# A change to a kernel

A Trainium2 kernel in raw Bass. Each change is traced through the code before it is run; then its result is given, and at the end why.

## The inputs

From the reference program:

~~~python
D_MODEL = 2048
BATCH = 1
SEQ = 128
DEPTH = 2
DEC_BATCH = 1
DEC_SEQ = 128
PAST_LEN = 128
GRID_W = 64
HEAD_DIM = 128
N_HEADS_A = D_MODEL // (2 * HEAD_DIM)
N_HEADS_B = D_MODEL // (2 * HEAD_DIM)
N_KV_B = max(1, N_HEADS_B // 4)
G_B = N_HEADS_B // N_KV_B
NA_ROWS = 8
NA_COLS = 16
WIN_B = 128
BLK = 128
D_RNN = D_MODEL
N_RG_BLOCKS = 16
RG_BLOCK = D_RNN // N_RG_BLOCKS
CONV_W = 4
CONV_PAD_L = 2
RG_C = 8.0
D_FF = 4 * D_MODEL
ROPE_BASE = 10000.0
EPS = 1e-6
NEG = -1e30
N_ATT_LAYERS = (DEPTH + 1) // 2
N_REC_LAYERS = DEPTH // 2
QA_W = N_HEADS_A * HEAD_DIM
QB_W = N_HEADS_B * HEAD_DIM
KVB_W = N_KV_B * HEAD_DIM
D_ATT_IN = 3 * QA_W + QB_W + 2 * KVB_W
D_ATT_OUT = QA_W + QB_W
kernel_name = "hybrid_diffusion_na_swa_rglru_step"
~~~

The reference program's inputs, by name, type and shape:

~~~text
x_prompt: float32 [1, 128, 2048]
x_sample: float32 [1, 128, 2048]
c: float32 [1, 2048]
cache_a_k: float32 [1, 1, 128, 8, 128]
cache_a_v: float32 [1, 1, 128, 8, 128]
cache_b_k: float32 [1, 1, 128, 2, 128]
cache_b_v: float32 [1, 1, 128, 2, 128]
state_rg_fwd: float32 [1, 1, 2048]
state_rg_bwd: float32 [1, 1, 2048]
c_ctx: float32 [2048]
w_ada: float32 [2, 2048, 12288]
b_ada: float32 [2, 12288]
g_pre_mix: float32 [2, 2048]
g_post_mix: float32 [2, 2048]
g_pre_ffn: float32 [2, 2048]
g_post_ffn: float32 [2, 2048]
w_att_in: float32 [1, 2048, 4608]
w_att_out: float32 [1, 2048, 2048]
sink_b: float32 [1, 2, 4]
rpb_a: float32 [1, 8, 15, 31]
w_rec_in: float32 [1, 2048, 4096]
conv_w: float32 [1, 4, 2048]
conv_b: float32 [1, 2048]
w_rg_a: float32 [1, 2, 16, 128, 128]
b_rg_a: float32 [1, 2, 2048]
w_rg_x: float32 [1, 2, 16, 128, 128]
b_rg_x: float32 [1, 2, 2048]
rg_lambda: float32 [1, 2, 2048]
w_rec_out: float32 [1, 2048, 2048]
w_ff1: float32 [2, 2048, 8192]
w_ff2: float32 [2, 8192, 2048]
~~~

## The kernel

This version passes the check below. Parts that the changes do not touch are left out, as marked.

~~~python
import concourse.bass as bass
from concourse import mybir
from contextlib import ExitStack
D = 2048
T = 128
NG = 2
P = 128
KC = D // P
FF = 4 * D
HD = 128
NA = 8
NKV = 2
# ... lines 13 to 16 left out
EPS = 1e-6
SCALE = float(HD) ** -0.5
BLK = 512
QKV_BLOCKS = QKV_W // BLK
TILE = 4
NRAW = 4
NSPLIT = 4
GELU_C = 0.7978845608028654
class Sweep:
    def __init__(self, name, mode, weight, col0, n, tiles, out, blocks=None):
        self.name, self.mode, self.weight, self.col0, self.n, self.tiles, self.out, self.blocks = \
# ... lines 28 to 39 left out
        self.kind, self.p = kind, p
        self.s, self.at, self.t, self.m, self.sum = (of.get(k) for k in ("s", "at", "t", "m", "sum"))
# ... lines 42 to 46 left out
ADA = [(0, b, "cols") for b in (0, 4, 1, 5, 2, 6)] + [(0, 8, "gate"), (0, 3, "cols"), (0, 7, "cols")]
# ... lines 48 to 53 left out
ATT_ADA = (12, 13, 14, 15)
NORM_FILL = {"ff1_0": 20, "rec_in_a": 37, "ff1_1": 44}
# ... lines 56 to 79 left out
def plan(w):
    S = {s.name: s for s in (
# ... lines 82 to 93 left out
    for name, sweep, order in SECTIONS:
        tiles = []
        for kind in order:
# ... lines 97 to 101 left out
                tiles.append(Tile4("D", None, b=ada // TILE))
# ... lines 103 to 122 left out
def hybrid_step(nc, A, out):
# ... lines 124 to 127 left out
    AX = mybir.AxisListType.X
    def tiles_of(w):
        return w.rearrange("(t c p) n -> t p c n", c=TILE, p=P)
    W = {
        "att_in": tiles_of(A["w_att_in"][0]), "att_out": tiles_of(A["w_att_out"][0]),
        "rec_in": tiles_of(A["w_rec_in"][0]), "rec_out": tiles_of(A["w_rec_out"][0]),
        "ff1_0": tiles_of(A["w_ff1"][0]), "ff1_1": tiles_of(A["w_ff1"][1]),
        "ff2_0": tiles_of(A["w_ff2"][0]), "ff2_1": tiles_of(A["w_ff2"][1]),
    }
    W_ada = [tiles_of(A["w_ada"][layer]) for layer in range(2)]
    S, SEC, SEQ = plan(W)
    ctx = ExitStack()
    with ctx:
        def sb(name, shape, dt=fp32):
            return ctx.enter_context(nc.sbuf_tensor(name, shape, dt))
        def sem(name):
            return ctx.enter_context(nc.semaphore(name))
# ... lines 145 to 149 left out
        gate = sb("gate", [P, NG, D])
        R = sb("R", [P, 16384])
# ... lines 152 to 157 left out
        ident = sb("ident", [P, P])
        flip = sb("flip", [P, P])
        sel = sb("sel", [P, 4])
        sel_r = sb("sel_r", [P, 2], fp32r)
        sel_half = sel[:, 0:2]
        vec_a = sb("vec_a", [P, 96])
        vec_r = sb("vec_r", [P, 13 * KC])
        window = sb("window", [P, T])
        rope_cos = sb("rope_cos", [P, 64])
# ... lines 167 to 173 stand in the diff
        hidden = R[:, :].rearrange("p (c t) -> p c t", t=NG * T)
        DIRECT_IN = {
            "hidden_tail": tuple(R[:, o:o + 1024].rearrange("p (a n) -> p a n", a=2) for o in (14336, 15360)),
            "gate": tuple(gate[:, g, 1024:2048].rearrange("p (a n) -> p a n", a=2) for g in range(NG)),
            "hidden_head": tuple(R[:, o:o + 1024].rearrange("p (a n) -> p a n", a=2) for o in (0, 1024)),
# ... lines 179 to 197 left out
        gel = R[:, 9216:10240].rearrange("p (c n) -> p c n", c=4)
        decay = R[:, 10240:12288].rearrange("p (c d n) -> p c d n", c=4, d=2)
        drive = R[:, 12288:14336].rearrange("p (c d n) -> p c d n", c=4, d=2)
        root = R[:, 14336:16384].rearrange("p (c d n) -> p c d n", c=4, d=2)
        diag = R[:, 0:256].rearrange("p (g t) -> p g t", g=NG)
        h_mod = R[:, 256:1280].rearrange("p (s c g t) -> p s c g t", s=2, c=2, g=NG)
# ... lines 204 to 209 stand in the diff
        ssq = small[:, 0:8].rearrange("p (g b) -> p g b", g=NG)
        ssq_x = small[:, 8:12].rearrange("p (g b) -> p g b", g=NG)
        mean = small[:, 12:14]
        rstd = small[:, 14:16]
        half_neg = small[:, 16:18]
        gs = small[:, 18:50].rearrange("p (c g) -> p c g", g=NG)
        mx = small[:, 50:58].rearrange("p (g h) -> p g h", g=NG)
# ... lines 217 to 222 stand in the diff
        ps = [ctx.enter_context(nc.psum_tensor(f"bank{i}", [P, BLK], fp32)) for i in range(8)]
        raw_landed = [[sem(f"raw_landed{i}_{q}") for q in range(2)] for i in range(NRAW)]
        hi_ready = sem("hi_ready")
        lo_ready = sem("lo_ready")
        half_used = sem("half_used")
# ... lines 228 to 230 left out
        g0_done = sem("g0_done")
        chunk_done = sem("chunk_done")
        out_read_act = sem("out_read_act")
        out_read_dve = sem("out_read_dve")
# ... lines 235 to 244 left out
        x_landed = sem("x_landed")
# ... lines 246 to 261 left out
        lam_abs = sem("lam_abs")
        lam_exp = sem("lam_exp")
# ... lines 264 to 269 stand in the diff
        turned = sem("turned")
        mod_ready = sem("mod_ready")
# ... lines 272 to 312 left out
        sums = [T4 for T4 in ms if T4.end and T4.s.mode == "token"]
        ACT_READS, DVE_READS, BANK_OF, BANK_FREED = [], [], [], {}
        act_n = dve_n = 0
        held = {}
        for T4 in (T4 for T4 in ms if T4.end):
# ... lines 318 to 337 left out
        for T4 in SEQ:
# ... lines 339 to 342 left out
        for name, tiles in SEC.items():
            for k, T4 in enumerate(tiles):
                if T4.kind == "D":
                    last = max(x.m for x in tiles[:k] if x.kind == "M")
# ... lines 347 to 365 left out
        def direct_home(b):
            if DIRECT[b][0] != "ff2_0":
                return "hidden_tail"
            return "hidden_head" if b == last_direct("ff2_0") else "gate"
        def ada_rows_of(b):
            return 32 * NG if b in DIRECT else P
        def m0(section):
            return next(T4.m for T4 in SEC[section] if T4.kind == "M")
        def sum_at(section, blk):
# ... lines 375 to 390 stand in the diff
            return False, QB0 + (i - 2) * BLK, KB0 + (i - 2) * HD, VB0 + (i - 2) * HD, NA + i - 2, 1
        def landed(T4, q):
            return raw_landed[T4.p % NRAW][q], 16 * (T4.p // NRAW + 1)
        class Steps:
            def __init__(self, eng, sem):
                self.eng, self.sem, self.n, self.ahead = eng, sem, 0, 0
            def __call__(self, ins):
                self.n += 1
                ins.then_inc(self.sem, 1)
                self.eng.wait_ge(self.sem, self.n + self.ahead)
        @block.sync
        def _(sp):
            def transfer(T4):
# ... lines 404 to 408 left out
                for q in range(2):
                    if T4.p >= NRAW:
                        old = SEQ[T4.p - NRAW]
                        if old.kind == "M":
                            sp.wait_ge(lo_ready, 2 * old.m + q + 1)
                        elif q == 0:
                            sp.wait_ge(ada_used, TILE * old.b + old.a + 1)
                    sp.dma_start(raw[:, T4.p % NRAW, 2 * q:2 * q + 2, :], w[:, 2 * q:2 * q + 2, col:col + BLK])\
                        .then_inc(raw_landed[T4.p % NRAW][q], 16)
            def piece(b, i, n):
                layer, col, _ = ADA[b]
                if i < 2:
                    if DIRECT[b][0] == "ff1_0":
                        sp.wait_ge(pv_done, 4)
# ... lines 423 to 429 stand in the diff
                    sp.wait_ge(piece_used, n - 1)
                sp.dma_start(DIRECT_IN[direct_home(b)][1][:, i % 2, :], W_ada[layer][i // TILE][:, i % TILE, col * BLK:(col + 1) * BLK])\
# ... lines 432 to 434 left out
            sp.dma_start(stage[0:96, 0, :], A["vectors"][0:96, :]).then_inc(vec_a_landed, 16)
            sp.dma_start(ident[:, :], A["ident"]).then_inc(id_landed, 16)
            sp.dma_start(sel[:, :], A["sel"]).then_inc(id_landed, 16)
            for T4 in SEQ:
                transfer(T4)
# ... lines 440 to 446 stand in the diff
        def _(pool):
            def ada_loads(b):
                layer, col, kind = ADA[b]
                if b > 0:
                    pool.wait_ge(ada_freed, b)
                src = A["b_ada"][layer:layer + 1, col * BLK:(col + 1) * BLK]
                pool.dma_start(bias_rows[0:2 * NG, :], src.broadcast_to([2 * NG, BLK])).then_inc(bias_landed, 16)
                if kind == "gate":
                    name, at = ("g_post_ffn", col - 20) if col >= 20 else ("g_post_mix", col - 8)
                    pool.wait_ge(ada_fin, b)
                    src = A[name][layer:layer + 1, at * BLK:(at + 1) * BLK]
                    pool.dma_start(gain_rows[:, :], src.broadcast_to([P, BLK])).then_inc(gain_landed, 16)
            def ada_loads_of(section):
# ... lines 460 to 473 stand in the diff
            pool.dma_start(x[:, 0, :], A["x_prompt"][0]).then_inc(x_landed, 16)
            pool.dma_start(x[:, 1, :], A["x_sample"][0]).then_inc(x_landed, 16)
# ... lines 476 to 480 left out
            def load_rpb(quad):
                to = biases[quad]
                for r in range(2):
                    for rk in range(2):
                        at = 4 * quad * RPB_ROWS * RPB_COLS + (rk - r + 7) * RPB_COLS - 48
                        src = bass.AP(tensor=A["rpb_a"].tensor, offset=at,
                                      ap=[[1, GRID_W], [RPB_ROWS * RPB_COLS, 4], [1, GRID_W]])
# ... lines 488 to 494 stand in the diff
            ada_loads_of("att_in_0")
            pool.wait_ge(xt_ready, 4)
# ... lines 497 to 503 left out
            pool.wait_ge(out_read_dve, QKV_DONE)
            for a, c0, c1 in (("new_a_k", KA0, VA0), ("new_a_v", VA0, QB0), ("new_b_k", KB0, VB0),
                              ("new_b_v", VB0, QKV_W)):
                pool.dma_start(out[a][0, 0].rearrange("t h d -> t (h d)"), qkv[:, 0, c0:c1]).then_inc(stored, 16)
# ... lines 508 to 538 left out
        def _(pe):
# ... lines 540 to 555 left out
            def ada_direct(b):
# ... lines 557 to 561 left out
                                          start=True, stop=True)
                mm.then_inc(ada_used, TILE)
            def norm_fill(section, n0, n1):
# ... lines 565 to 575 stand in the diff
                else:
                    pe.wait_ge(ada_row, gates_to(b) + 1)
                if b > 0:
                    pe.wait_ge(ada_fin, b)
                rows = ada_rows_of(b)
                if ADA[b][2] == "cols":
                    to = ps[4 if b in ATT_ADA else 5]
# ... lines 583 to 621 left out
            def main_tile(T4):
# ... lines 623 to 633 left out
                for q in range(2):
# ... lines 635 to 643 left out
                    if whole:
                        for lane in range(lanes):
                            mm = half(lane, q, s.deep and q == 1)
                            if s.deep and q == 1 and lane == 0:
                                mm.then_inc(g0_done, 1)
                        mm.then_inc(half_used, 1)
                if not whole:
                    for lane in range(lanes):
                        for q in range(2):
                            mm = half(lane, q, q == 1)
                            if lane == lanes - 1:
                                mm.then_inc(half_used, 1)
                            elif q == 1:
                                mm.then_inc(g0_done if s.mode == "token" else chunk_done, 1)
            def last_tiles(pair):
                for g in range(NG):
                    for T4 in pair:
                        for q in range(2):
# ... lines 662 to 665 left out
                            if g == 1:
                                mm.then_inc(half_used, 1)
                    if g == 0:
                        mm.then_inc(g0_done, 1)
# ... lines 670 to 708 left out
            def turn_first(q):
                pe.wait_ge(diag_ready, 1)
                for j in range(2 * q, 2 * q + 2):
# ... lines 712 to 717 left out
                    for c in range(2):
                        for g in range(NG):
                            at = (c * NG + g) * T
                            mm = nc.tensor.matmul(ps[6 + j % 2][:, at:at + T], x[:, g, (2 * j + c) * P:(2 * j + c + 1) * P],
                                                  diag_first[:, g, :], start=True, stop=True)
                    mm.then_inc(turned, 1)
# ... lines 724 to 729 stand in the diff
                        pe.wait_ge(mod_ready, n * KC // 2 + j - 2)
                    for c in range(2):
                        for g in range(NG):
                            at = (c * NG + g) * T
                            mm = nc.tensor.matmul(ps[NORM_BANKS[j % 3]][:, at:at + T], x[:, g, (2 * j + c) * P:(2 * j + c + 1) * P],
                                                  diag[:, g, :], start=True, stop=True)
# ... lines 736 to 758 left out
            def att_turn(i):
                _, q0, k0, _, h0, nk = heads_of(i)
                if i == 0:
                    pe.wait_ge(out_read_dve, QKV_DONE)
# ... lines 763 to 815 left out
            nc.tensor.transpose(ps[5][:, 0:96], stage[0:96, 0, :], ident[0:96, 0:96]).then_inc(vec_turned, 1)
            pe.wait_ge(vec_r_landed, 32)
            nc.tensor.transpose(ps[6][:, 0:112], stage[0:112, 1, :], ident[0:112, 0:112])
            nc.tensor.transpose(ps[6][:, 112:208], stage[0:96, 2, :], ident[0:96, 0:96]).then_inc(vec_turned, 1)
# ... lines 820 to 834 left out
            att_tiles = [T4 for T4 in SEC["att_out"] if T4.kind == "A"]
# ... lines 836 to 872 left out
        def _(act):
            split_done = set()
            def split(m, q):
# ... lines 876 to 885 left out
                if n >= NSPLIT:
                    act.wait_ge(half_used, n - NSPLIT + 1)
# ... lines 888 to 892 left out
            def split_early(name, h0, h1):
                for h in range(h0, h1):
                    split(m0(name) + h // 2, h % 2)
            def out_ready(T4, g):
                if g == 0:
                    act.wait_ge(g0_done, T4.sum + 1)
                else:
                    act.wait_ge(half_used, 2 * T4.m + 2)
            def token_out(T4, g):
# ... lines 902 to 905 left out
                if s.deep:
                    nc.scalar.activation(qkv[:, g, T4.blk * BLK:(T4.blk + 1) * BLK], ps[BANK_OF[T4.sum] + g][:, :], ACT.Copy)\
                        .then_inc(out_read_act, 1)
                else:
# ... lines 910 to 915 stand in the diff
                    act.wait_ge(chunk_done, 3 * T4.sum + m + 1)
                else:
                    act.wait_ge(half_used, 2 * T4.m + 2)
# ... lines 919 to 923 left out
                else:
                    dst = hidden[:, at:at + 1, :]
                    if T4.blk == 14 and m == 0:
                        act.wait_ge(ada_used, TILE * (last_direct(s.name) + 1))
# ... lines 928 to 956 left out
            def gelu_squares(blk):
                act.wait_ge(chunk_read, 4 * sum_at("rec_in_b", blk) + 4)
# ... lines 959 to 962 left out
                nc.scalar.activation(gel, gr[:, bass.ds(4 * blk, 4), :], ACT.Square,
                                     scale=(0.044715 * GELU_C) ** 0.5).then_inc(gelu_square, 1)
# ... lines 965 to 974 left out
            def section(name):
                for T4 in SEC[name]:
# ... lines 977 to 980 left out
                    for q in range(2):
# ... lines 982 to 990 left out
                        if s.out == "gr":
# ... lines 992 to 994 left out
                                gelu_tanhs(T4.blk - 1)
                            if hh in RG_TANHS_AT:
# ... lines 997 to 1027 stand in the diff
                for j in range(KC // 2):
                    if j >= h0:
                        split_early(ahead, j, j + 1)
                    act.wait_ge(mod_ready, n * KC // 2 + j + 1)
                    nc.scalar.activation(xt[:, 2 * j:2 * j + 2, 0:NG * T],
                                         h_mod[:, j % 2].rearrange("p c g t -> p c (g t)"), ACT.Copy).then_inc(mod_hi, 1)
# ... lines 1034 to 1049 left out
            def att_scale(i):
# ... lines 1051 to 1054 left out
                nc.scalar.activation(prob_p.rearrange("p h t -> p (h t)"), ps[5][:, :], ACT.Copy, scale=SCALE).then_inc(scores_scaled, 1)
            def att_exp(i):
# ... lines 1057 to 1059 left out
                for g, pr in ((0, prob_p), (1, prob_s)):
                    for j in range(4):
                        e = nc.scalar.activation(pr[:, j, :], pr[:, j, :], ACT.Exp, bias=mx[:, g, j:j + 1],
                                                 accum_out=den[:, g, j:j + 1])
                e.then_inc(exp_done, 1)
            def att_copy_probs(i):
                q0 = heads_of(i)[1]
                act.wait_ge(probs_turned, i + 1)
                nc.scalar.activation(qkv[:, 0, q0:q0 + BLK], ps[PROB_BANKS[i][0]][:, :], ACT.Copy).then_inc(probs_copied_act, 1)
# ... lines 1069 to 1074 left out
            steps = Steps(act, act_step)
            hidden0 = {"ff2_0": 0, "ff2_1": 4 * FF // BLK}
            act.wait_ge(vec_ready, 1)
# ... lines 1078 to 1085 stand in the diff
                section(f"att_in_{q}")
            flush("att_in_3")
            att_copy_qk(0)
# ... lines 1089 to 1091 left out
            for i in range(4):
# ... lines 1093 to 1097 left out
                else:
                    split_early("att_out", 6, 8)
                att_heads(i)
                if i < 3:
                    att_exp(i + 1)
                if i < 2:
# ... lines 1104 to 1114 stand in the diff
            section("rec_in_b")
            split_early("rec_out", 0, 2)
            flush("rec_in_b")
            y_rounded(0, 2)
            split_early("rec_out", 2, 4)
# ... lines 1120 to 1122 left out
            split_early("rec_out", 4, 6)
            y_rounded(4, 6)
# ... lines 1125 to 1131 stand in the diff
            flush("ff2_1")
        @block.vector
        def _(dve):
            steps = Steps(dve, dve_step)
# ... lines 1136 to 1151 left out
            def split_early(name, h0, h1):
                for h in range(h0, h1):
                    split(m0(name) + h // 2, h % 2)
            def token_out(T4, g):
                s, k = T4.s, T4.sum
                if s.deep and T4.t > 0:
                    if g == 0:
                        dve.wait_ge(g0_done, k + 1)
                    else:
                        dve.wait_ge(half_used, 2 * T4.m + 2)
                    if T4.t == 1:
                        dve.wait_ge(out_read_act, ACT_READS[k - s.n] + g + 1)
                    else:
                        dve.wait_ge(out_read_dve, DVE_READS[k - s.n] + g + 1)
# ... lines 1166 to 1172 stand in the diff
                s, n = T4.s, 4 * T4.sum + m
                dve.wait_ge(lo_copied, n + 1)
# ... lines 1175 to 1178 left out
                V.tensor_tensor(dst, ps[m][:, 0:NG * T], dst, ALU.add).then_inc(chunk_read, 1)
# ... lines 1180 to 1192 left out
            def direct_product(b, i, n, g):
                sums, pieces = DIRECT_IN[direct_home(b)]
                if g == 0:
# ... lines 1196 to 1198 left out
                    elif n:
                        dve.wait_ge(ada_used, TILE * (PIECE_BLOCK[n - 1] + 1))
# ... lines 1201 to 1207 left out
            def ada_sum_out(b):
                dve.wait_ge(ada_used, TILE * (b + 1))
                dve.wait_ge(bias_landed, 16 * (b + 1))
                if b > 0:
                    dve.wait_ge(ada_small, b)
                rows = slice(0, ada_rows_of(b))
                V.tensor_tensor(ada_sum[rows, :], ps[4][rows, :], bias_rows[rows, :], ALU.add).then_inc(ada_freed, 1)
            def ada_split(b):
# ... lines 1216 to 1219 left out
                V.scalar_tensor_tensor(out=ada_rows[rows, :], in0=ada_rows[rows, :].bitcast(fp32), scalar=sel[rows, 2:3],
                                       in1=ada_sum[rows, :], op0=ALU.mult, op1=ALU.add).then_inc(ada_row, 1)
# ... lines 1222 to 1226 left out
            def ada_store(b):
                layer, col, kind = ADA[b]
# ... lines 1229 to 1240 left out
            def section(name):
                for T4 in SEC[name]:
# ... lines 1243 to 1246 left out
                    for q in range(2):
# ... lines 1248 to 1263 left out
                        if s.out == "gr":
                            if T4.blk > 0 and hh in RG_SCAN_AT:
                                rg_scan(T4.blk - 1, RG_SCAN_AT.index(hh))
                            if hh in RG_DRIVE_AT:
                                rg_drive(T4.blk, RG_DRIVE_AT.index(hh))
                            if T4.blk > 0 and hh == 3:
                                gelu_arguments(T4.blk - 1)
                            if T4.blk > 0 and hh == 6:
# ... lines 1272 to 1277 stand in the diff
                        ada_store(ADA_AT[m - 1])
            def gate_of(T4):
                layer = 0 if T4.s.name in ("att_out", "ff2_0") else 1
                col = 11 if T4.s.tiles == 4 else 20 + T4.blk
                return ada_index(layer, col) + 1
            def flush(name):
# ... lines 1284 to 1324 stand in the diff
                dve.wait_ge(ada_fin, NORM_ADA[n])
                steps(V.scalar_tensor_tensor(out=gs, in0=cols[:, 1], scalar=1.0,
                                             in1=vec_a[:, gain:gain + KC].unsqueeze(2).broadcast_to([P, KC, NG]),
                                             op0=ALU.add, op1=ALU.mult))
                def rest(j):
                    dve.wait_ge(mod_hi, n * KC // 2 + j + 1)
                    V.tensor_tensor(xt[:, 2 * j:2 * j + 2, NG * T:2 * NG * T],
                                    h_mod[:, j % 2].rearrange("p c g t -> p c (g t)"),
                                    xt[:, 2 * j:2 * j + 2, 0:NG * T].bitcast(fp32), ALU.subtract).then_inc(xt_ready, 1)
                for j in range(KC // 2):
                    dve.wait_ge(turned, n * KC // 2 + j + 1)
                    if j >= 2:
                        dve.wait_ge(xt_ready, n * KC // 2 + j - 1)
                    for c in range(2):
                        for g in range(NG):
                            at = (c * NG + g) * T
                            e = V.tensor_scalar(h_mod[:, j % 2, c, g, :], ps[NORM_BANKS[j % 3]][:, at:at + T],
# ... lines 1342 to 1349 stand in the diff
            def norm_first(q):
                cs = slice(4 * q, 4 * q + 4)
                dve.wait_ge(ada_fin, ada_index(0, 4 + q) + 1)
                steps(V.scalar_tensor_tensor(out=gs[:, cs], in0=ada_cols[:, 1, cs], scalar=1.0,
# ... lines 1354 to 1373 left out
            def add_window(quad):
                dve.wait_ge(ctx_turned, quad + 2)
                V.tensor_tensor(biases[quad][:, :, :], ps[7 - quad][:, :].rearrange("p (h t) -> p h t", h=4),
                                window[:, :].unsqueeze(1).broadcast_to([P, 4, T]), ALU.add).then_inc(bias_ready, 1)
            def rope(n):
                c0, c1 = ((QB0, QB0 + BLK), (QB0 + BLK, KB0), (KB0, VB0))[n]
                dve.wait_ge(out_read_dve, DVE_READS[ms[m0("att_in_3") + n].sum] + NG)
# ... lines 1381 to 1390 left out
                V.tensor_tensor(x2, x2, rope_b[:, 0:h], ALU.add).then_inc(roped, 1)
# ... lines 1392 to 1397 left out
            def att_max(i):
                near = i < 2
                dve.wait_ge(scores_done, i + 1)
                if near:
                    V.scalar_tensor_tensor(out=prob_s[:, :, 0:T], in0=ps[6][:, :].rearrange("p (h t) -> p h t", h=4),
                                           scalar=SCALE, in1=biases[i][:, :, :], op0=ALU.mult, op1=ALU.add).then_inc(near_scaled, 1)
# ... lines 1404 to 1452 left out
            def convolve(blk):
# ... lines 1454 to 1457 left out
                dve.wait_ge(chunk_read, 4 * sum_at("rec_in_a", blk) + 4)
# ... lines 1459 to 1471 left out
                for m in range(4):
                    V.scalar_tensor_tensor(out=ys[m][:, :, 0:T - 1], in0=xs[m][:, :, 1:T],
                                           scalar=param(CONV_W + 3 * KC, m), in1=ys[m][:, :, 0:T - 1],
                                           op0=ALU.mult, op1=ALU.add).then_inc(conv_ready, 1)
# ... lines 1476 to 1484 left out
            def rg_scan(it, j):
# ... lines 1486 to 1496 left out
                for d in range(2):
                    end = 0 if d else T - 1
                    V.tensor_scalar(states[:, bass.ds(d * KC + n, 1)], root[:, j, d, end:end + 1], 0.5, None, ALU.mult)
                V.tensor_tensor(xc[:, bass.ds(n, 1)].rearrange("p o g t -> p (o g t)"), root[:, j, 0, :],
                                root[:, j, 1, :], ALU.add).then_inc(scanned, 1)
            def gelu_arguments(blk):
                dve.wait_ge(gelu_square, blk + 1)
                V.scalar_tensor_tensor(out=gel, in0=gel, scalar=GELU_C, in1=gr[:, bass.ds(4 * blk, 4), :],
                                       op0=ALU.add, op1=ALU.mult).then_inc(gelu_arg, 1)
            def outputs(blk):
                dve.wait_ge(gelu_tanh, blk + 1)
                V.scalar_tensor_tensor(out=gel, in0=gel, scalar=1.0, in1=gr[:, bass.ds(4 * blk, 4), :],
                                       op0=ALU.add, op1=ALU.mult).then_inc(gelu_ready, 1)
# ... lines 1510 to 1514 left out
            def y_rest(p0, p1):
                for pair in range(p0, p1):
                    dve.wait_ge(y_hi, pair + 1)
# ... lines 1518 to 1524 stand in the diff
            V.memset(ssq_x, 0.0).then_inc(cleared, 1)
            dve.wait_ge(vec_turned, 1)
            V.tensor_copy(vec_a[:, :], ps[5][:, 0:96]).then_inc(vec_ready, 1)
            dve.wait_ge(cond_tanh, 1)
            steps(V.scalar_tensor_tensor(out=silu_t[:, 1, :], in0=silu_t[:, 0, :], scalar=1.0, in1=vec_a[:, 0:2 * KC],
# ... lines 1530 to 1535 left out
            steps(V.tensor_copy(sel_r[:, :], sel[:, 0:2]))
            V.tensor_scalar(sel_half, sel_half, 0.5, None, ALU.mult).then_inc(sel_ready, 1)
            dve.wait_ge(vec_turned, 2)
            V.tensor_copy(vec_r[:, :], ps[6][:, 0:208]).then_inc(vec_ready, 1)
# ... lines 1540 to 1546 stand in the diff
            norm_first(0)
            for q in range(4):
                section(f"att_in_{q}")
# ... lines 1550 to 1600 left out
            split_early("rec_out", 7, 8)
            y_rest(6, 8)
            section("rec_out")
            closing("rec_out", 3, "ff1_1", 5 * KC)
            section("ff1_1")
# ... lines 1606 to 1612 stand in the diff
         ("new_rg_fwd", (1, 1, D)), ("new_rg_bwd", (1, 1, D))]
_WHOLE = ["x_prompt", "x_sample", "cache_a_k", "cache_a_v", "cache_b_k", "cache_b_v", "w_ada", "b_ada",
          "g_post_mix", "g_post_ffn", "w_att_in", "w_att_out", "sink_b", "rpb_a", "w_rec_in", "w_rg_a",
# ... lines 1616 to 1653 left out
~~~

## The check

Each version is built for the chip and then run in the instruction-level simulator with its race detector on. The run must end, and the outputs must be finite and agree with the reference within bounds. A version can fail by a data race, a semaphore race, a deadlock, NaN or inf, wrong values, a read of memory that it has not written, or a refusal by the build. The simulator fills memory that was never written with NaN and refuses most reads of bytes that still belong to an earlier tile.

## Change 1, to the kernel above

~~~diff
--- before.py
+++ after.py
@@ -167,7 +167,7 @@
         rope_sin = sb("rope_sin", [P, 64])
         rpb = sb("rpb", [P, 4, T])
         th_a = rpb[:, :, :].rearrange("p (d h) t -> p d (h t)", d=2)
-        small = sb("small", [P, 82])
+        small = sb("small", [P, 86])
         ada_last = rope_sin[:, :].rearrange("p (a c g) -> p a c g", a=2, g=NG)
         pick = window[:, 0:NG * 32].rearrange("p (g k) -> p g k", g=NG)
         decay_cols = vec_a[:, 0:2 * KC]
@@ -204,6 +204,8 @@
         diag_first = R[:, 11776:12032].rearrange("p (g t) -> p g t", g=NG)
         h_first = R[:, 12032:13056].rearrange("p (s c g t) -> p s c g t", s=2, c=2, g=NG)
         junk = R[:, 4096:8192].rearrange("p (a n) -> p a n", a=4)
+        SUMS_OUT = {name: (R[:, at:at + BLK], R[:, at + BLK:at + 2 * BLK])
+                    for name, at in (("att_out", 11776), ("ff2_0", 4096), ("rec_out", 4096))}
         stage = R[:, 2048:2048 + 3 * P].rearrange("p (a k) -> p a k", a=3)
         lam_t = R[:, 3072:3072 + 6 * 2 * KC].rearrange("p (a k) -> p a k", a=6)
         silu_t = R[:, 3584:3584 + 2 * NG * KC].rearrange("p (a k) -> p a k", a=2)
@@ -217,6 +219,11 @@
         den = small[:, 58:66].rearrange("p (g h) -> p g h", g=NG)
         sink = small[:, 66:74]
         sink_e = small[:, 74:82].rearrange("p (g h) -> p g h", g=NG)
+        sum_xy = small[:, 50:58].rearrange("p (g b) -> p g b", g=NG)
+        sum_yy = small[:, 58:66].rearrange("p (g b) -> p g b", g=NG)
+        all_xy, all_yy = small[:, 74:76], small[:, 76:78]
+        mean_x = small[:, 82:84]
+        rstd_x = small[:, 84:86]
         states = rope_cos[:, 0:2 * KC]
         state_rows = rpb[0:2 * KC, 0, :]
         CONV_W, CONV_B, B_A, B_X, LAM, H0 = 0, 64, 80, 112, 144, 176
@@ -264,6 +271,8 @@
         rg_ready = sem("rg_ready")
         x_ready = sem("x_ready")
         ssq_ready = sem("ssq_ready")
+        xy_done = sem("xy_done")
+        yy_done = sem("yy_done")
         mean_ready = sem("mean_ready")
         rstd_ready = sem("rstd_ready")
         diag_ready = sem("diag_ready")
@@ -375,16 +384,28 @@
             return next(T4.sum for T4 in SEC[section] if T4.kind == "M" and T4.blk == blk)
         RG_GATES_AT, RG_TANHS_AT, RG_DRIVE_AT, RG_SCAN_AT = (0, 2, 3, 5), (2, 3, 5, 7), (3, 4, 6, 7), (0, 1, 3, 5)
         NORM_BANKS = (6, 7, 5)
-        PIECES = [(g, c, c + 1024) for g in range(NG) for c in (0, 1024)]
-        LAST_PIECES = PIECES[:2] + [(1, c, c + BLK) for c in range(0, D, BLK)]
+        PIECES = [(g, c0, c1) for c0, c1 in ((0, 512), (512, 1024), (1024, 2048)) for g in range(NG)]
+        OP_SECTIONS = ("att_out", "ff2_0", "rec_out", "ff2_1")
+        LAST_PIECES = [(0, 0, 1024), (0, 1024, 2048)] + [(1, c, c + BLK) for c in range(0, D, BLK)]
         PROB_BANKS = ((0, 1, 2), (0, 1, 2), (0, 1, 2), (5, 6, 7))
         VALUE_BANKS = ((3, 2), (3, 2), (3, 2), (5, 6))
         NORM_BEFORE = ("att_in_0", "ff1_0", "rec_in_a", "ff1_1")
         NORM_ADA = {0: 8, 1: 20, 2: 28, 3: 44}
         def RES_RSTD(n, g):
-            return 3 * n - 1 + g
-        def NORM_RSTD(n):
-            return 3 * n + 1
+            return 4 * n - 2 + (2 * g if n < 4 else g)
+        def NORM_RSTD(n, g):
+            return 4 * n - 1 + 2 * g if n else 1
+        def last_tile(name):
+            return [T4 for T4 in SEC[name] if T4.kind == "M"][-1]
+        SUMS_AT = {}
+        for name in ("att_out", "ff2_0", "rec_out"):
+            tiles = [T4 for T4 in SEC[name] if T4.kind == "M"]
+            ends = {T4.blk: T4 for T4 in tiles if T4.end}
+            for i in range(4):
+                SUMS_AT[tiles[len(tiles) - 8 + i].m] = ((ends[i // 2], i % 2),)
+            SUMS_AT[tiles[-1].m] = ((ends[2], 0), (ends[2], 1))
+        def sums_to(T4, g):
+            return 8 * OP_SECTIONS.index(T4.s.name) + 2 * T4.blk + g
         def heads_of(i):
             if i < 2:
                 return True, QA0 + i * BLK, KA0 + i * BLK, VA0 + i * BLK, 4 * i, 4
@@ -423,7 +444,7 @@
                     elif DIRECT[b][0] == "ff1_1":
                         sp.wait_ge(scanned, KC)
                     elif direct_home(b) == "gate":
-                        sp.wait_ge(x_ready, 4)
+                        sp.wait_ge(x_ready, 6)
                     else:
                         sp.wait_ge(lo_ready, 2 * (m0("ff2_0") + 33) + 2)
                 if n >= 2:
@@ -440,7 +461,7 @@
                 if T4.p in pieces_with:
                     piece(*pieces_with[T4.p])
             for k, (g, c0, c1) in enumerate(LAST_PIECES):
-                sp.wait_ge(x_ready, 12 + k + 1)
+                sp.wait_ge(x_ready, 18 + k + 1)
                 sp.dma_start(out["y_prompt" if g == 0 else "y_sample"][0][:, c0:c1], x[:, g, c0:c1]).then_inc(y_stored, 16)
             sp.wait_ge(y_stored, 16 * len(LAST_PIECES))
         @block.gpsimd
@@ -460,14 +481,14 @@
                 for T4 in SEC[section]:
                     if (T4.kind == "D" or T4.kind == "A" and T4.a == 0) and T4.b not in (*NORM_FILL.values(), ATT_ADA[0]):
                         ada_loads(T4.b)
-            def rsqrt(n, gs):
+            def rsqrt(to, of, n, gs):
                 pool.wait_ge(mean_ready, n)
-                nc.gpsimd.tensor_tensor(rstd[:, gs], mean[:, gs], half_neg[:, gs], ALU.pow).then_inc(rstd_ready, 1)
+                nc.gpsimd.tensor_tensor(to[:, gs], of[:, gs], half_neg[:, gs], ALU.pow).then_inc(rstd_ready, 1)
             def norm_rsqrts(n):
                 for g in range(NG):
-                    rsqrt(RES_RSTD(n, g), slice(g, g + 1))
-                if n < 4:
-                    rsqrt(NORM_RSTD(n), slice(0, NG))
+                    rsqrt(rstd, mean, RES_RSTD(n, g), slice(g, g + 1))
+                    if n < 4:
+                        rsqrt(rstd_x, mean_x, NORM_RSTD(n, g), slice(g, g + 1))
             pool.wait_ge(cleared, 1)
             pool.dma_start(stage[0:112, 1, :], A["vectors"][96:208, :]).then_inc(vec_r_landed, 16)
             pool.dma_start(stage[0:96, 2, :], A["vectors"][208:304, :]).then_inc(vec_r_landed, 16)
@@ -488,7 +509,7 @@
                         pool.dma_start(to[GRID_W * r:GRID_W * (r + 1), :, GRID_W * rk:GRID_W * (rk + 1)], src)\
                             .then_inc(rpb_landed, 16)
             ada_loads(0)
-            rsqrt(NORM_RSTD(0), slice(0, NG))
+            rsqrt(rstd_x, mean_x, NORM_RSTD(0, 0), slice(0, NG))
             ada_loads(1)
             load_rpb(0)
             load_rpb(1)
@@ -565,11 +586,11 @@
                 for T4 in [T4 for T4 in SEC[section] if T4.kind == "A"][n0:n1]:
                     ada_tile(T4)
             def opening(n, section):
-                norm_fill(section, 0, TILE)
+                norm_fill(section, 0, TILE - 1)
                 if n == 3:
                     pe.wait_ge(state_rows_ready, 1)
                 turn_normed(n, 0, 3)
-                norm_fill(section, TILE, TILE + 2)
+                norm_fill(section, TILE - 1, TILE + 2)
             def ada_end(b):
                 if ADA[b][2] == "cols":
                     pe.wait_ge(ada_freed, b + 1)
@@ -724,6 +745,7 @@
             def turn_normed(n, j0, j1):
                 pe.wait_ge(diag_ready, n + 1)
                 for j in range(j0, j1):
+                    pe.wait_ge(x_ready, 6 * (n - 1) + min(2 * (j // 2) + 2, 6))
                     if j == 2:
                         pe.wait_ge(ada_fin, NORM_ADA[n])
                     if j >= 3:
@@ -910,6 +932,12 @@
                     act.wait_ge(out_read_act, ACT_READS[T4.sum] + g)
                     nc.scalar.activation(ps[7][:, :], ps[BANK_OF[T4.sum] + g][:, :], ACT.Square,
                                          accum_out=ssq[:, g, T4.blk:T4.blk + 1]).then_inc(out_read_act, 1)
+            def squares_of_y(T4, g):
+                act.wait_ge(out_read_dve, DVE_READS[T4.sum] + g + 1)
+                act.wait_ge(yy_done, sums_to(T4, g))
+                at = slice(T4.blk * BLK, (T4.blk + 1) * BLK)
+                nc.scalar.activation(SUMS_OUT[T4.s.name][1], gate[:, g, at], ACT.Square, scale=D ** -0.5,
+                                     accum_out=sum_yy[:, g, T4.blk:T4.blk + 1]).then_inc(yy_done, 1)
             def feature_out(T4, m):
                 s = T4.s
                 if m < 3:
@@ -997,31 +1025,30 @@
                                 rg_tanhs(T4.blk, RG_TANHS_AT.index(hh))
                             if hh == 7:
                                 rg_roots(T4.blk)
+                    for of, g in SUMS_AT.get(m, ()):
+                        squares_of_y(of, g)
             def flush(name):
-                T4 = [x for x in SEC[name] if x.kind == "M"][-1]
+                T4 = last_tile(name)
                 out(T4)
                 out_done.add(T4.m)
-            def closing(name, n, ahead):
-                T4 = [x for x in SEC[name] if x.kind == "M"][-1]
+            def closing(name, ahead):
+                T4 = last_tile(name)
                 out_done.add(T4.m)
                 token_out(T4, 0)
+                squares_of_y(T4, 0)
                 split_early(ahead, 0, 2)
                 token_out(T4, 1)
-                squares_of_x(n, 0)
-                squares_of_x(n, 1)
+                squares_of_y(T4, 1)
                 split_early(ahead, 2, 4)
             def norm_first(q):
                 for j in range(2 * q, 2 * q + 2):
                     act.wait_ge(mod_ready, j + 1)
                     nc.scalar.activation(xt[:, 2 * j:2 * j + 2, 0:NG * T],
                                          h_first[:, j % 2].rearrange("p c g t -> p c (g t)"), ACT.Copy).then_inc(mod_hi, 1)
-            def squares_of_x(n, g):
+            def squares_of_x(g):
                 for k in range(2 * g, 2 * g + 2):
                     c = k - 2 * g
-                    if n == 0:
-                        act.wait_ge(x_landed, 32)
-                    else:
-                        act.wait_ge(x_ready, 4 * (n - 1) + k + 1)
+                    act.wait_ge(x_landed, 32)
                     nc.scalar.activation(junk[:, k, :], x[:, g, c * 1024:(c + 1) * 1024], ACT.Square,
                                          accum_out=ssq_x[:, g, c:c + 1]).then_inc(ssq_ready, 1)
             def norm(n, ahead, h0):
@@ -1078,8 +1105,8 @@
             nc.scalar.activation(silu_t[:, 0, :], vec_a[:, 0:2 * KC], ACT.Tanh, scale=0.5).then_inc(cond_tanh, 1)
             act.wait_ge(lam_abs, 1)
             nc.scalar.activation(lam_t[:, 1, :], lam_t[:, 0, :], ACT.Exp, scale=-1.0).then_inc(lam_exp, 1)
-            squares_of_x(0, 0)
-            squares_of_x(0, 1)
+            squares_of_x(0)
+            squares_of_x(1)
             split_early("att_in_0", 0, 1)
             norm_first(0)
             for q in range(4):
@@ -1104,11 +1131,11 @@
                     att_copy_qk(i + 2)
                     split_early("att_out", 2 * i, 2 * i + 2)
             section("att_out")
-            closing("att_out", 1, "ff1_0")
+            closing("att_out", "ff1_0")
             norm(1, "ff1_0", 4)
             section("ff1_0")
             section("ff2_0")
-            closing("ff2_0", 2, "rec_in_a")
+            closing("ff2_0", "rec_in_a")
             norm(2, "rec_in_a", 4)
             section("rec_in_a")
             act.wait_ge(rg_ready, 1)
@@ -1125,7 +1152,7 @@
             split_early("rec_out", 6, 8)
             y_rounded(6, 8)
             section("rec_out")
-            closing("rec_out", 3, "ff1_1")
+            closing("rec_out", "ff1_1")
             norm(3, "ff1_1", 4)
             section("ff1_1")
             section("ff2_1")
@@ -1166,7 +1193,12 @@
                     dst = qkv[:, g, T4.blk * BLK:(T4.blk + 1) * BLK]
                     V.tensor_tensor(dst, ps[BANK_OF[k] + g][:, :], dst, ALU.add).then_inc(out_read_dve, 1)
                 elif not s.deep:
-                    dve.wait_ge(out_read_act, ACT_READS[k] + g + 1)
+                    if T4 is not last_tile(s.name):
+                        dve.wait_ge(out_read_act, ACT_READS[k] + g + 1)
+                    elif g == 0:
+                        dve.wait_ge(g0_done, k + 1)
+                    else:
+                        dve.wait_ge(half_used, 2 * T4.m + 2)
                     dst = gate[:, g, T4.blk * BLK:(T4.blk + 1) * BLK]
                     V.tensor_tensor(dst, ps[BANK_OF[k] + g][:, :], dst, ALU.mult).then_inc(out_read_dve, 1)
             def feature_out(T4, m):
@@ -1272,6 +1304,8 @@
                                 outputs(T4.blk - 1)
                         if m in PIECE_AT:
                             direct_product(*PIECE_AT[m], q)
+                    for of, g in SUMS_AT.get(m, ()):
+                        products_of_xy(of, g)
                     if m in ADA_AT:
                         ada_rows_out(ADA_AT[m])
                     if m - 1 in ADA_AT:
@@ -1284,41 +1318,57 @@
                 T4 = [x for x in SEC[name] if x.kind == "M"][-1]
                 out(T4)
                 out_done.add(T4.m)
-            def mean_of(sums, gs):
-                steps(V.tensor_reduce(mean[:, gs], sums[:, gs, :], AX, ALU.add))
-                V.tensor_scalar(mean[:, gs], mean[:, gs], 1.0 / D, EPS, ALU.mult, ALU.add).then_inc(mean_ready, 1)
+            def mean_of(to, sums, gs):
+                steps(V.tensor_reduce(to[:, gs], sums[:, gs, :], AX, ALU.add))
+                V.tensor_scalar(to[:, gs], to[:, gs], 1.0 / D, EPS, ALU.mult, ALU.add).then_inc(mean_ready, 1)
+            def products_of_xy(T4, g):
+                dve.wait_ge(out_read_dve, DVE_READS[T4.sum] + g + 1)
+                dve.wait_ge(xy_done, sums_to(T4, g))
+                at = slice(T4.blk * BLK, (T4.blk + 1) * BLK)
+                V.scalar_tensor_tensor(out=SUMS_OUT[T4.s.name][0], in0=gate[:, g, at], scalar=2.0 / D, in1=x[:, g, at],
+                                       op0=ALU.mult, op1=ALU.mult, accum_out=sum_xy[:, g, T4.blk:T4.blk + 1])\
+                    .then_inc(xy_done, 1)
             def token_mean(name, g):
-                T4 = [x for x in SEC[name] if x.kind == "M"][-1]
+                T4 = last_tile(name)
                 out_done.add(T4.m)
                 dve.wait_ge(ada_fin, gate_of(T4))
                 token_out(T4, g)
-                mean_of(ssq, slice(g, g + 1))
-            def residual(n, g, pieces):
-                dve.wait_ge(out_read_dve, DVE_READS[sum_at(OP_SECTIONS[n - 1], 3)] + g + 1)
+                if name in SUMS_OUT:
+                    products_of_xy(T4, g)
+                dve.wait_ge(out_read_act, ACT_READS[T4.sum] + g + 1)
+                mean_of(mean, ssq, slice(g, g + 1))
+            def mean_after(name, n, g):
+                T4, gs = last_tile(name), slice(g, g + 1)
+                dve.wait_ge(xy_done, sums_to(T4, g) + 1)
+                V.tensor_reduce(all_xy[:, gs], sum_xy[:, gs, :], AX, ALU.add)
+                dve.wait_ge(yy_done, sums_to(T4, g) + 1)
+                steps(V.tensor_reduce(all_yy[:, gs], sum_yy[:, gs, :], AX, ALU.add))
                 dve.wait_ge(rstd_ready, RES_RSTD(n, g))
-                for g_, c0, c1 in pieces:
-                    if g_ == g:
-                        V.scalar_tensor_tensor(out=x[:, g, c0:c1], in0=gate[:, g, c0:c1], scalar=rstd[:, g:g + 1],
-                                               in1=x[:, g, c0:c1], op0=ALU.mult, op1=ALU.add).then_inc(x_ready, 1)
+                steps(V.scalar_tensor_tensor(out=all_xy[:, gs], in0=all_yy[:, gs], scalar=rstd[:, gs], in1=all_xy[:, gs],
+                                             op0=ALU.mult, op1=ALU.add))
+                steps(V.scalar_tensor_tensor(out=mean_x[:, gs], in0=all_xy[:, gs], scalar=rstd[:, gs], in1=mean_x[:, gs],
+                                             op0=ALU.mult, op1=ALU.add))
+                V.tensor_scalar(mean_x[:, gs], mean_x[:, gs], EPS, None, ALU.max).then_inc(mean_ready, 1)
+            def residual(n, pieces):
+                for g, c0, c1 in pieces:
+                    dve.wait_ge(out_read_dve, DVE_READS[sum_at(OP_SECTIONS[n - 1], 3)] + g + 1)
+                    dve.wait_ge(rstd_ready, RES_RSTD(n, g))
+                    V.scalar_tensor_tensor(out=x[:, g, c0:c1], in0=gate[:, g, c0:c1], scalar=rstd[:, g:g + 1],
+                                           in1=x[:, g, c0:c1], op0=ALU.mult, op1=ALU.add).then_inc(x_ready, 1)
             def closing(name, n, ahead, gain):
                 token_mean(name, 0)
+                mean_after(name, n, 0)
                 split_early(ahead, 0, 2)
-                residual(n, 0, PIECES[:1])
                 token_mean(name, 1)
-                residual(n, 0, PIECES[1:])
-                residual(n, 1, PIECES)
-                ada_sum_out(NORM_FILL[ahead])
-                norm_scale(n, ahead, 2)
-                norm(n, gain, ahead, 3)
-            def norm_scale(n, ahead, h):
-                dve.wait_ge(ssq_ready, 4 * (n + 1))
-                mean_of(ssq_x, slice(0, NG))
-                if ahead:
-                    split_early(ahead, h, h + 1)
-                dve.wait_ge(rstd_ready, NORM_RSTD(n))
-                to = diag_first if n == 0 else diag
+                mean_after(name, n, 1)
+                residual(n, PIECES[:2])
+                norm_diag(n, diag)
+                residual(n, PIECES[2:4])
+                norm(n, gain, ahead, 2)
+            def norm_diag(n, to):
+                dve.wait_ge(rstd_ready, NORM_RSTD(n, 1))
                 for g in range(NG):
-                    e = V.tensor_scalar(to[:, g, :], ident[:, :], rstd[:, g:g + 1], None, ALU.mult)
+                    e = V.tensor_scalar(to[:, g, :], ident[:, :], rstd_x[:, g:g + 1], None, ALU.mult)
                 e.then_inc(diag_ready, 1)
             def norm(n, gain, ahead, h0):
                 cols = ada_last if n == 3 else ada_cols
@@ -1342,8 +1392,12 @@
                                                 gs[:, 2 * j + c, g:g + 1], cols[:, 0, 2 * j + c, g:g + 1],
                                                 ALU.mult, ALU.add)
                     e.then_inc(mod_ready, 1)
-                    if j:
+                    if j == 0:
+                        ada_sum_out(NORM_FILL[ahead])
+                    else:
                         rest(j - 1)
+                    if j == 1:
+                        residual(n, PIECES[4:])
                     if j >= h0:
                         split_early(ahead, j, j + 1)
                 rest(KC // 2 - 1)
@@ -1518,7 +1572,6 @@
                     V.tensor_tensor(xt[:, 2 * pair:2 * pair + 2, NG * T:2 * NG * T],
                                     xc[:, 2 * pair:2 * pair + 2].rearrange("p c g t -> p c (g t)"),
                                     xt[:, 2 * pair:2 * pair + 2, 0:NG * T].bitcast(fp32), ALU.subtract).then_inc(y_split, 1)
-            OP_SECTIONS = ("att_out", "ff2_0", "rec_out", "ff2_1")
             V.memset(bias_rows[:, :], 0.0)
             V.memset(half_neg, -0.5)
             steps(V.memset(cond[:, :, :], 0.0))
@@ -1540,7 +1593,9 @@
             dve.wait_ge(vec_ready, 2)
             decay_rates()
             ada_rows_out(0)
-            norm_scale(0, None, 0)
+            dve.wait_ge(ssq_ready, 4)
+            mean_of(mean_x, ssq_x, slice(0, NG))
+            norm_diag(0, diag_first)
             ada_store(0)
             ada_rows_out(1)
             ada_store(1)
@@ -1606,7 +1661,7 @@
             section("ff2_1")
             for g in range(NG):
                 token_mean("ff2_1", g)
-                residual(4, g, LAST_PIECES)
+                residual(4, [piece for piece in LAST_PIECES if piece[0] == g])
 _OUTS = [("y_prompt", (1, T, D)), ("y_sample", (1, T, D)),
          ("new_a_k", (1, 1, T, NA, HD)), ("new_a_v", (1, 1, T, NA, HD)),
          ("new_b_k", (1, 1, T, NKV, HD)), ("new_b_v", (1, 1, T, NKV, HD)),
~~~

### Trace

1. Hunks in order.
 - `small` grows from 82 to 86 columns. `SUMS_OUT` names scratch in `R`: 11776:12800 for att_out, 4096:5120 for ff2_0 and rec_out.
 - `sum_xy`, `sum_yy`, `all_xy` and `all_yy` alias `mx`, `den` and `sink_e`. `mean_x` and `rstd_x` take columns 82:86.
 - Semaphores `xy_done` and `yy_done` are new.
 - `PIECES` becomes six pieces. `RES_RSTD`, `NORM_RSTD`, `SUMS_AT` and `sums_to` are new or renumbered.
 - SP: the `x_ready` thresholds become 6 and 18+k+1.
 - Pool: `rsqrt(to, of, n, gs)` now makes two results per g.
 - PE: `opening` does three fill tiles before the turns and three after; `turn_normed` waits on `x_ready`.
 - ACT: `squares_of_y` is added; `squares_of_x` stays only for the start.
 - DVE: the last token tile no longer waits for ACT's read. `products_of_xy`, `mean_after` and `norm_diag` are added; `residual` and `ada_sum_out` move.

2. Arithmetic. The new mean of squares is mean(x²) + r·(2/D)Σxy + r²·Σy²/D. `products_of_xy` has `scalar=2.0 / D`. `squares_of_y` has `scale=D ** -0.5` inside the square, giving y²/D. `mean_after` forms `all_yy*rstd + all_xy`, then multiplies by `rstd` and adds `mean_x`, which is the formula. EPS enters once at norm 0 through `mean_of(mean_x, ssq_x, ...)` and persists. Cancellation in fp32 is small, and `ALU.max` with EPS guards the power.

3. Are the reciprocal-root counts consistent? For n=0 `NORM_RSTD` is 1. For n=1 the sequence is RES 2, NORM 3, RES 4, NORM 5. For n=3 it is 10, 11, 12, 13, and for n=4 it is 14, 15. DVE raises `mean_ready` in `token_mean` 0, `mean_after` 0, `token_mean` 1, `mean_after` 1, the same order. Pool's loop waits in that order and skips the norm part at n=4. Each `mean_x` rewrite follows DVE's wait for the previous `NORM_RSTD(n, 1)`, so Pool's old read has ended.

4. Are the `yy_done` and `xy_done` counts consistent? For att_out, `SUMS_AT` gives blk 0 g0, g1, blk 1 g0, g1, then blk 2 g0, g1 at the last tile, and the closing does blk 3. `sums_to` gives 0 to 7. ff2_0 gives 8 to 15 and rec_out 16 to 23. Only one engine increments each semaphore, and each wait precedes its own increment. `token_mean` skips the products for ff2_1, and no `mean_after` is called there.

5. Do the closings deadlock? ACT does `token_out(T4, 0)`, then `squares_of_y(T4, 0)`, which waits for DVE's product. DVE's `token_out` now waits only for `g0_done`, so it proceeds. It then waits for `out_read_act`, which ACT raised before `squares_of_y`. `mean_after` waits for `yy_done`, which ACT raises before its early split. DVE's `split_early(ahead, 0, 2)` follows. For g=1 the same cycle uses `half_used` 2m+2. No circle appears.

6. Does PE read `x` too early? j=0 and 1 cover columns 0:512 and wait for 6(n-1)+2; the first two pieces are those columns for both g. j=2 and 3 cover 512:1024 and wait for +4. j=4 to 7 wait for +6. Pieces 0 to 3 precede DVE's norm loop. Pieces 4 and 5 come at DVE j=1, before DVE needs `turned` for j=4. The SP thresholds follow: three norms give 18, and `LAST_PIECES` adds six.

7. Can the moved `ada_sum_out` block? DVE at j=0 waits for the fourth fill tile. PE issues that tile after turns 0, 1 and 2. Those need `diag_ready`, pieces 0 to 3 and `ada_fin` at `NORM_ADA[n]`, all without `ada_sum_out` of the fill block. Their banks 6, 7 and 5 need no `mod_ready` before j=3. DVE half 2 is still split after `ada_sum_out`, as before. The gate piece on SP now waits for x_ready 6, which follows the fourth fill tile; its place among the transfers is in left-out lines.

8. Aliases. `mx` and `den` belong to attention; the first sums are in the last eight tiles of att_out. ACT reads `mx` before `exp_done` and is in order itself. ACT's first `sum_yy` write waits for a `out_read_dve` value from att_out, after DVE's attention work. `all_xy` is first written in the closing. In `mean_after` the unstepped `all_xy` reduce is followed by a stepped reduce on the same queue before its reader; the Trainium skill's vector page says one intervening op removes the stale read.

9. Scratch in `R`. For ff2_0, 4096:5120 is hidden chunks 16 to 19. ACT at tile len-8 has passed a split that needs `half_used` up to tile m-2. In block-major order that is t=6 of the last block, after t=4; the plan's order is left out, as are the neighbours of 11776 in attention and of 4096 in the recurrent part. Nothing printed contradicts them. `diag` at 0:256 is written only after both g of the last tile.

10. New readers of `gate`. ACT waits for `out_read_dve` before squaring. Blocks 0 to 2 are squared earlier on the same queue, and `mean_after` waits for block 3's `yy_done`. Later gate writes follow.

11. The removed wait. For the last tile, DVE reads `ps[BANK_OF[k] + g]` after `g0_done` (g=0) or `half_used` (g=1), while ACT squares the same bank after the same count. Nothing orders the two. The Trainium skill's PSUM page says even two reads by different engines on one bank and quadrant collide on silicon. Is there a write in the pair? No: DVE writes `gate`, ACT writes `ps[7]`. As memory contents the pair is harmless. Whether the race detector flags read against read is not shown.

12. Could PE overwrite that bank before ACT's read? The turns and ff1 matmuls follow `diag_ready`, which follows `mean_of`, which waits for `out_read_act` of both g. Other tiles keep their old wait, so bank freeing by `out_read_dve` still covers ACT there. Fill tiles use `ps[4]`.

13. Operands: Pool touches only `small` in SBUF. The product has two SBUF tensors starting at partition 0 and an immediate scalar. Its accumulator output is the least familiar form, and no printed rule forbids it.

14. Weighing. Counts, order and arithmetic close. The riskiest new access is DVE's last-tile read beside ACT's read of one bank; the later `dve.wait_ge(out_read_act, ...)` protects the sums and the bank's reuse, but not the simultaneous reads. No conflicting write is found, so a pass is forecast, with a bank conflict as the main alternative.

Verdict before the run: it passes the check (chance of passing: 62 in 100).

### Result

The version failed with a data race.

~~~text
PsumBankConflict: PSUM bank conflict (core 0): Activation READ(bank2) and the earlier DVE READ(bank2) both use PSUM bank 2, partitions 0-31, and nothing orders them: the earlier instruction is DVE instruction #381 and engine Activation is only synchronized with DVE instructions through #375.
Prior Instruction I-19231 : DVE TensorTensor wait:S[g0_done]>=40 out=[dt.float32@gate_set+1536:[[4096, 128], [1, 512]]] in=[dt.float32@bank2_set:[[512, 128], [1, 512]], dt.float32@gate_set+1536:[[4096, 128], [1, 512]]] op=AluOpType.mult  update:S[out_read_dve]++1
Current Instruction I-15659 : ACT Activation wait:S[out_read_act]>=24 out=[dt.float32@bank7_set:[[512, 128], [1, 512]], dt.float32@small_set+3:[[86, 128], [1, 1]]] in=[dt.float32@bank2_set:[[512, 128], [1, 512]], 0, 1, 0] func=ActivationFunctionType.Square  update:S[out_read_act]++1
~~~

## Trying a fix

Step 11 found it: DVE's multiply, waiting only for g0_done>=40, and ACT's Square, waiting for out_read_act>=24, read bank2 unordered. The repair restores DVE's wait for ACT's read, here count 25; g 1 and ff2_1 share this line.

~~~diff
--- before.py
+++ after.py
@@ -1194,10 +1194,5 @@
                     V.tensor_tensor(dst, ps[BANK_OF[k] + g][:, :], dst, ALU.add).then_inc(out_read_dve, 1)
                 elif not s.deep:
-                    if T4 is not last_tile(s.name):
-                        dve.wait_ge(out_read_act, ACT_READS[k] + g + 1)
-                    elif g == 0:
-                        dve.wait_ge(g0_done, k + 1)
-                    else:
-                        dve.wait_ge(half_used, 2 * T4.m + 2)
+                    dve.wait_ge(out_read_act, ACT_READS[k] + g + 1)
                     dst = gate[:, g, T4.blk * BLK:(T4.blk + 1) * BLK]
                     V.tensor_tensor(dst, ps[BANK_OF[k] + g][:, :], dst, ALU.mult).then_inc(out_read_dve, 1)
~~~

ACT raises the awaited count in token_out before squares_of_y waits for DVE, so the order closes the conflict in both groups without a circle. ACT's own wait covers the matmul. No count or space changes. The remaining risk is a hidden fault in later sections, above all the scratch at 4096:5120 or the moved fill tile, whose neighbours are partly left out. A pass is more likely than not. Chance of passing: 68 in 100.

The patched version passed the check.

The run confirms that ordering DVE's read after ACT's removes the fault, and the check found no second one; the patched version was not run on a chip. The call of `out_ready` in ACT's `token_out` stands in left-out lines, so the statement that ACT's own wait covers the matmul rests on them. It is a cure. It gives up the overlap of the last tile's multiply with ACT's square and keeps the rest of the change. `dve.wait_ge(out_read_act, ACT_READS[T4.sum] + g + 1)` in `token_mean` is now redundant, since `token_out` waits for the same count.

## Why change 1 failed

The Trainium skill's page on PSUM decides the case: no two engines may use one bank and quadrant at once, reads against reads included. Before the change the restored line kept them apart for every such tile. The fault is real on trn2 where the two reads overlap in time: the page measures overlapping ScalarE and VectorE reads as an error on 20 of 20 executes, and says that colliding readers mostly get wrong data. This kernel on a chip: not run.

The trace in hindsight. Step 11 found the exact pair and then dropped it: "As memory contents the pair is harmless." It assumed that a bank conflict needs a write, in the same step that cited the PSUM page saying two reads collide. It also said "Whether the race detector flags read against read is not shown"; that was true of the text it had, but the rule it had just cited was reason to forecast a failure. The removed `out_read_act` wait, set beside `out_ready` with its `act.wait_ge(g0_done, T4.sum + 1)`, showed two engines released by one event onto one bank.

Step 5 treated "DVE's `token_out` now waits only for `g0_done`, so it proceeds" as a gain for progress and did not ask what the old wait had kept apart.

Step 12 is right that the later wait protects the bank's reuse, but that does not order the two reads. Step 14 repeated the error by weighing "No conflicting write is found" as grounds for a pass.

To carry over. When a change removes a wait between two engines' uses of one PSUM bank and quadrant, check for another order between them, even if both only read and even if they touch different columns: on trn2 one bank and quadrant admits only one of TensorE, ScalarE and VectorE at a time.
